# A change to a kernel

A Trainium2 kernel in raw Bass. Each change is traced through the code before it is run; then its result is given, and at the end why.

## The inputs

From the reference program:

~~~python
D_MODEL = 1024
BATCH = 1
SEQ = 512
DEPTH = 1
CHUNK = 64
RWKV_HEADS = 16
RWKV_HEAD_DIM = 64
RWKV_DIM = RWKV_HEADS * RWKV_HEAD_DIM
DECAY_LORA = 64
ICL_LORA = 64
GATE_LORA = 128
RWKV_COLS = 3 * RWKV_DIM + DECAY_LORA + ICL_LORA + GATE_LORA
RWKV_SPLITS = (RWKV_DIM, 2 * RWKV_DIM, 3 * RWKV_DIM, 3 * RWKV_DIM + DECAY_LORA, 3 * RWKV_DIM + DECAY_LORA + ICL_LORA)
GN_EPS = 64e-5
ATT_HQ = 16
ATT_HKV = 4
ATT_GROUP = ATT_HQ // ATT_HKV
ATT_DH = 64
WINDOW = 128
WINDOW_CHUNKS = WINDOW // CHUNK
Q_COLS = ATT_HQ * ATT_DH
KV_COLS = ATT_HKV * ATT_DH
QKV_COLS = Q_COLS + 2 * KV_COLS
N_BRANCH = 2
GATE_COLS = N_BRANCH * D_MODEL
IN_COLS = RWKV_COLS + QKV_COLS + GATE_COLS
D_FF = 2816
CONV_WIDTH = 3
RMS_EPS = 1e-6
NEG_INF = -1e30
kernel_name = 'hybrid_rwkv7_swa_sink_convffn'
_drawn_inputs = setup_inputs
def setup_inputs(seed: int = 0) -> dict:
    key = jax.random.key(seed)
    ks = jax.random.split(key, 32)
    f32 = jnp.float32
    L = DEPTH
    def nrm(k, shape, scale):
        return jax.random.normal(k, shape, f32) * scale
    return {
        'x': nrm(ks[0], (BATCH, SEQ, D_MODEL), 1.0),
        'norm1_g': 1.0 + nrm(ks[1], (L, D_MODEL), 0.05),
        'w_in': nrm(ks[2], (L, D_MODEL, IN_COLS), D_MODEL ** -0.5),
        'rwkv_mu': jax.random.uniform(ks[3], (L, RWKV_COLS), f32),
        'w0': jax.random.uniform(ks[4], (L, RWKV_DIM), f32, -6.0, 0.0),
        'w2': nrm(ks[5], (L, DECAY_LORA, RWKV_DIM), 0.1),
        'a0': nrm(ks[6], (L, RWKV_DIM), 0.5),
        'a2': nrm(ks[7], (L, ICL_LORA, RWKV_DIM), ICL_LORA ** -0.5),
        'g2': nrm(ks[8], (L, GATE_LORA, RWKV_DIM), GATE_LORA ** -0.5),
        'k_k': 0.85 + nrm(ks[9], (L, RWKV_DIM), 0.05),
        'k_a': 1.0 + nrm(ks[10], (L, RWKV_DIM), 0.05),
        'r_k': nrm(ks[11], (L, RWKV_HEADS, RWKV_HEAD_DIM), 0.1),
        'lnx_w': 1.0 + nrm(ks[12], (L, RWKV_DIM), 0.05),
        'lnx_b': nrm(ks[13], (L, RWKV_DIM), 0.02),
        'b_qkv': nrm(ks[14], (L, QKV_COLS), 0.02),
        'attn_sink': nrm(ks[15], (L, ATT_HQ), 1.0),
        'gate_b': nrm(ks[16], (L, GATE_COLS), 0.1),
        'w_proj_a': nrm(ks[17], (L, RWKV_DIM, D_MODEL), RWKV_DIM ** -0.5),
        'w_proj_b': nrm(ks[18], (L, Q_COLS, D_MODEL), Q_COLS ** -0.5),
        'w_out': nrm(ks[19], (L, D_MODEL, D_MODEL), D_MODEL ** -0.5),
        'norm2_g': 1.0 + nrm(ks[20], (L, D_MODEL), 0.05),
        'w_up': nrm(ks[21], (L, D_MODEL, 2 * D_FF), D_MODEL ** -0.5),
        'conv_w': nrm(ks[22], (L, CONV_WIDTH, 2 * D_FF), CONV_WIDTH ** -0.5),
        'conv_b': nrm(ks[23], (L, 2 * D_FF), 0.02),
        'w_down': nrm(ks[24], (L, D_FF, D_MODEL), D_FF ** -0.5),
        'normf_g': 1.0 + nrm(ks[25], (D_MODEL,), 0.05),
    }
def setup_inputs(seed=0):
    import zlib
    import numpy as np
    out = dict(_drawn_inputs(seed))
    spreads = {}
    factors = {'w2': 4.484,
     'k_k': 4.216,
     'k_a': 3.26,
     'lnx_w': 3.757,
     'lnx_b': 8.0,
     'b_qkv': 4.393,
     'attn_sink': 8.0,
     'gate_b': 4.425,
     'conv_b': 4.033}
    for name, (base, spread) in spreads.items():
        noise = np.random.default_rng([zlib.crc32(name.encode()), seed]).standard_normal(out[name].shape)
        drawn = base * np.exp(spread * noise) if base else spread * noise
        out[name] = __import__('jax').numpy.asarray(drawn.astype(out[name].dtype))
    for name, factor in factors.items():
        out[name] = (out[name] * factor).astype(out[name].dtype)
    return out
~~~

## The kernel

This version passes the check below. Parts that the changes do not touch are left out, as marked.

~~~python
from contextlib import ExitStack, contextmanager
import numpy as np
import concourse.bass as bass
from concourse import mybir
F32 = mybir.dt.float32
F32R = mybir.dt.float32r
F16 = mybir.dt.float16
U32 = mybir.dt.uint32
ALU = mybir.AluOpType
ACT = mybir.ActivationFunctionType
AX = mybir.AxisListType.X
P = 128
T = 512
D = 1024
KT = D // P
NT = T // P
C = 128
HD = 64
PAIRS = 8
DFF = 2816
FT = DFF // P
RW = 3328
QKV = 1536
AC = 64
LEVELS = 7
CHUNK_TILE = (1, 3, 5, 7, 9, 11, 13, 15)
RKV_TILES = 17
FILL_BANK = (7, 4, 7)
WARM = 24
HALF_EXP = float(-0.5 * np.exp(-0.5))
NEG = -1e30
RAW, HL = 4, 2
N_AUX, N_QKV, N_RKV, N_GATE, N_PROJ, N_OUT, N_UP = 0, 2, 14, 38, 54, 70, 78
N_FILL = N_RKV + RKV_TILES
FILL_V = N_GATE - N_FILL
# ... lines 36 to 41 stand in the diff
                  ("cw0", 2 * FT), ("cw1", 2 * FT), ("cw2", 2 * FT), ("cb", 2 * FT)):
    PARAMS[_name] = (N_PAR, _n)
    N_PAR += _n
PAR_ROWS = (126, 88, 88)
class Chain:
    def __init__(self, eng, sem):
        self.eng, self.sem, self.base, self.k = eng, sem, 0, 0
    def __call__(self, ins):
        self.k += 1
        ins.then_inc(self.sem, 1)
        self.eng.wait_ge(self.sem, self.base + self.k)
    @contextmanager
    def loop(self, count, per):
        start = self.base + self.k
        with self.eng.Fori(0, count) as i:
            self.base, self.k = i * per + start, 0
            yield i
            assert self.k == per, f"the body uses the chain {self.k} times"
        self.base, self.k = start + count * per, 0
def build(nc, x, norm1_g, w_in, rwkv_mu, w0, w2, a0, a2, g2, k_k, k_a, r_k, lnx_w, lnx_b,
          b_qkv, attn_sink, gate_b, w_proj_a, w_proj_b, w_out, norm2_g, w_up, conv_w,
          conv_b, w_down, normf_g, out):
    with ExitStack() as ctx:
        def sb(name, shape, dt=F32):
            return ctx.enter_context(nc.sbuf_tensor(name, shape, dt))
# ... lines 67 to 86 left out
        eps_col = sb("eps_col", [P, 2])
        sink = sb("sink", [P, 8])
        lora = sb("lora", [P, D])
        g2s = sb("g2s", [P, D])
# ... lines 91 to 95 left out
        stat = sb("stat", [P, 16])
# ... lines 97 to 101 left out
        K = 1024
# ... lines 103 to 115 left out
        XHL, ZR, QR, KVR = 0, 32 * K, 80 * K, 96 * K
# ... lines 117 to 124 left out
        xt = at(ZR, "xt", [P, NT, D])
        junk = at(QR, "junk", [P, D])
# ... lines 127 to 185 left out
        hh = at(ZR, "hh", [P, FT, T], F32R)
        hl = at(ZR + 2 * K * FT, "hl", [P, FT, T], F32R)
        X1 = ZR + 4 * K * FT
        x1 = at(X1, "x1", [P, KT, T])
        sq1 = at(X1 + 16 * K, "sq1", [P, 2, T])
        rs1 = at(X1 + 20 * K, "rs1", [P, T])
        ot = at(X1 + 16 * K, "ot", [P, 2, T])
        junk2 = at(X1 + 22 * K, "junk2", [P, D])
# ... lines 194 to 197 left out
        gf = at(X1 + 26 * K, "gf", [P, D])
        yt = at(XHL, "yt", [P, NT, D])
# ... lines 200 to 203 left out
        ps = [ctx.enter_context(nc.psum_tensor(f"ps{b}", [P, T], F32)) for b in range(8)]
# ... lines 205 to 321 left out
        y_done = sem("y_done")
        y_sum = sem("y_sum")
        y_sq = sem("y_sq")
        y_total = sem("y_total")
        y_rms = sem("y_rms")
        y_inv = sem("y_inv")
        y_gained = sem("y_gained")
        out_ready = [sem(f"out_ready{e}") for e in range(2)]
        stored = sem("stored")
# ... lines 331 to 336 left out
        w_q_v = w_in[0, :, RW:RW + D].rearrange("(k p) (h t c) -> h p k t c", p=P, h=2, c=HD)
        w_k_v = w_in[0, :, RW + D:RW + QKV].rearrange("(k p) (b h t c) -> b h p k t c", p=P, b=2,
                                                      h=2, c=HD)
        x_v = x[0].rearrange("(j p) c -> p j c", p=P)
        out_v = out[0].rearrange("(j p) c -> p j c", p=P)
        def flat(ap):
            return ap.rearrange("p a b -> p (a b)")
# ... lines 344 to 351 left out
        def _(sp):
            def load(n, b, pieces, reuse=True):
                if reuse:
                    sp.wait_ge(w_lo, n - 3)
                for dst, src in pieces:
                    sp.dma_start(dst, src).then_inc(loaded[b], 16)
# ... lines 358 to 360 left out
            def by_col(b, lo, hi):
                return [(raw[:, b, :, 0:HD], lo), (raw[:, b, :, HD:P], hi)]
            for j in range(NT):
                sp.dma_start(xt[:, j, :], x_v[:, j, :]).then_inc(x_in[j], 16)
            for n in range(2):
                load(n, n, by_k(n, w_in_v[:, :, 3 * D + n * P:3 * D + (n + 1) * P]), reuse=False)
            o = PARAMS["bq"][0]
            bq, bk = b_qkv[0][0:D], b_qkv[0][D:QKV]
            bqv = bq.rearrange("(h t d) -> h t d", h=2, d=HD)
            bkv = bk.rearrange("(b h t d) -> b h t d", b=2, h=2, d=HD)
            for h in range(2):
                dst = rows[:, 0, h * HD:(h + 1) * HD]
                sp.dma_start(dst[o:o + 8], bqv[h]).then_inc(rows_in, 16)
                sp.dma_start(dst[o + 8:o + 10], bkv[0][h]).then_inc(rows_in, 16)
                sp.dma_start(dst[o + 10:o + 12], bkv[1][h]).then_inc(rows_in, 16)
# ... lines 376 to 379 left out
            for u in range(4):
                b = (2 + u) % RAW
                kv, g = divmod(u, 2)
                load(N_QKV + 8 + u, b, by_col(b, w_k_v[kv][0][:, :, g, :], w_k_v[kv][1][:, :, g, :]))
            with sp.Fori(0, 6) as i:
# ... lines 385 to 387 left out
            with sp.Fori(0, 4) as i:
                for u in range(4):
                    b = (2 + u) % RAW
                    load(i * 4 + N_GATE + u, b,
                         by_k(b, w_in_v[:, :, RW + QKV:][:, :, bass.ts(i * 4 + u, P)]))
            with sp.Fori(0, 4) as i:
                for u in range(4):
                    b = (2 + u) % RAW
                    cols = bass.ts(i * 2 + u // 2, P)
                    if u % 2:
                        pieces = by_k(b, w_pa_v[:, :, cols])
                    else:
                        pieces = [(raw[0:HD, b], w_pb_v[0][:, :, cols]),
                                  (raw[HD:P, b], w_pb_v[1][:, :, cols])]
                    load(i * 4 + N_PROJ + u, b, pieces)
            with sp.Fori(0, 2) as i:
                for u in range(4):
                    b = (2 + u) % RAW
                    load(i * 4 + N_OUT + u, b, by_k(b, w_out_v[:, :, bass.ts(i * 4 + u, P)]))
            with sp.Fori(0, FT // 2) as i:
                for u in range(4):
                    b = (2 + u) % RAW
                    src = w_up_v[:, :, (u % 2) * DFF:][:, :, bass.ts(i * 2 + u // 2, P)]
                    load(i * 4 + N_UP + u, b, by_k(b, src))
            for u in range(FT):
# ... lines 413 to 426 stand in the diff
            chain = Chain(pool, pool_chain)
            def diagonal(t, value):
                chain(pool.memset(t[:, :], 0.0))
                chain(pool.affine_select(out=t[:, :], in_=t[:, :], compare_op=ALU.not_equal,
                                         fill=value, base=0, pattern=[[-1, P]],
                                         channel_multiplier=1))
            diagonal(ident, 1.0)
            pool.wait_ge(pool_chain, chain.k)
            pool.memset(eps_col[:, 0:1], 1e-6).then_inc(consts, 1)
            for name, src in (("ka", k_a[0]), ("rk", r_k[0].rearrange("h d -> (h d)")),
                              ("lw", lnx_w[0]), ("lb", lnx_b[0])):
                o, n = PARAMS[name]
                pool.dma_start(rows[o:o + n, 0, :], src.rearrange("(n p) -> n p", p=P))\
                    .then_inc(rows_in_pool, 16)
            for i in range(3):
                src = conv_w[0][i].rearrange("(n p) -> n p", p=P)
                dst = rows[(i % 2) * 44:(i % 2) * 44 + 44, 1 + i // 2, :]
                pool.dma_start(dst, src).then_inc(rows_in_pool, 16)
            pool.dma_start(rows[44:88, 2, :], conv_b[0].rearrange("(n p) -> n p", p=P))\
                .then_inc(rows_in_pool, 16)
            chain(pool.memset(notfirst[:, :], 0.0))
            chain(pool.memset(notfirst[:, 0:AC], NEG))
            chain(pool.memset(kb[:, :, 0:AC], 0.0))
            pool.memset(vb[:, :, 0:AC], 0.0).then_inc(consts, 1)
# ... lines 451 to 453 left out
            sv = attn_sink[0].rearrange("(half g ii b) -> b g ii half", half=2, g=2, ii=2)
            for b in range(2):
                for u in range(4):
                    g, ii = divmod(u, 2)
# ... lines 458 to 462 left out
            chain(pool.memset(eps_col[:, 1:2], 64e-5))
# ... lines 464 to 469 left out
            for i, value in enumerate((1.0, 1.0 / HD)):
# ... lines 471 to 499 left out
            def attention_out(c):
                pool.wait_ge(o_done, c + 1)
                cols = slice(c * AC, (c + 1) * AC)
                pool.dma_start(attn[:, :, cols], q[:, :, cols]).then_inc(q_stored, 16)
# ... lines 504 to 570 left out
            pool.dma_start(gf[:, :], normf_g.rearrange("(o n) -> o n", o=1).to_broadcast([P, D]))\
# ... lines 572 to 574 left out
        def _(act):
            chain = Chain(act, act_chain)
            def split(n, b, hb, first=False):
                act.wait_ge(loaded[b], load_values(n, b))
                if not first:
                    act.wait_ge(slot_done, n - 1)
                act.activation(flat(whi[:, hb]), flat(raw[:, b]), ACT.Copy).then_inc(w_hi, 1)
            def split_down(u):
# ... lines 583 to 586 left out
                act.activation(flat(dst[:, u % 2]), flat(raw[:, n % RAW]), ACT.Copy)\
                    .then_inc(w_hi, 1)
            def table(func):
                act.activation(spare[:, :], eps_col[:, 0:1], func)
# ... lines 591 to 596 left out
            table(ACT.Sqrt)
            for j in range(NT):
                if j == 2:
                    act.wait_ge(par_t, 1)
                    act.activation(par[:, 0:KT], ps[7][:, 0:KT], ACT.Copy).then_inc(g1_ready, 1)
                act.wait_ge(x_in[j], 16)
                chain(act.activation(junk[:, :], xt[:, j, :], ACT.Square,
                                     accum_out=stat[:, j:j + 1]))
                if j:
                    lo = 0 if j == 1 else j
                    act.activation(stat[:, 4 + lo:5 + j], stat[:, lo:j + 1], ACT.Sqrt,
                                   scale=1.0 / D, bias=eps_col[:, 0:1]).then_inc(x_sq, 1)
            split(0, 0, 0, first=True)
            act.wait_ge(g1_ready, 1)
            for k in range(KT):
                act.wait_ge(x_t, k + 1)
                act.activation(xh[:, k, :], ps[k][:, :], ACT.Copy,
                               scale=col["g1"][:, k:k + 1]).then_inc(xh_ready, 1)
            split(1, 1, 1, first=True)
            act.wait_ge(par_t, 2)
            act.activation(par[:, KT:N_PAR], ps[7][:, KT:N_PAR], ACT.Copy).then_inc(par_ready, 1)
            def keep(dst, n, bank, mt):
                act.wait_ge(slot_done, n + 1)
                act.activation(dst, ps[bank][:, :], ACT.Copy, scale=omu[:, mt:mt + 1] if
# ... lines 621 to 629 left out
            act.activation(lora_in[HD:P, :], mixed[HD:P, 0, :], ACT.Copy)
            act.activation(lora_g_in[:, :], mixed[:, 1, :], ACT.Sigmoid)
            def biased(dst, n, bank, func, bias):
                act.wait_ge(slot_done, n + 1)
                act.activation(dst, ps[bank][:, :], func, bias=bias).then_inc(ps_free, 1)
# ... lines 635 to 642 left out
            def window(c):
                act.activation(qc[:, :, :], q[:, :, bass.ds(c * AC, AC)], ACT.Copy,
                               scale=HD ** -0.5).then_inc(win_in, 1)
            def values(c):
                act.activation(vc[:, :, :], vb[:, :, bass.ds(c * AC, P)], ACT.Copy)\
                    .then_inc(vwin_in, 1)
            def values_back(c):
                act.wait_ge(vtok_ps, c + 1)
                act.activation(vtok[:, :, :, :],
                               ps[4][:, 0:2 * P].rearrange("p (g h v) -> p g h v", g=2, h=2),
                               ACT.Copy).then_inc(vtok_ready, 1)
            def exponentials(c):
                act.wait_ge(sc_ready, c + 1)
                for u in range(8):
                    act.activation(sc[:, u, :], sc[:, u, :], ACT.Exp, bias=nmx[:, u:u + 1],
                                   accum_out=den[:, u:u + 1])
# ... lines 659 to 662 left out
            def key_square(n):
                act.activation(t2[:, :], z[:, n + 8, :], ACT.Square, scale=pcol("kk", n))\
                    .then_inc(sq_ready, 1)
            def key_norm(n, bank=6):
                act.wait_ge(ss_ps, n + 1)
                act.activation(krow[:, :], ps[bank][:, 0:P], ACT.Sqrt).then_inc(norm_ready, 1)
            def key_norm_back(n, bank=6):
                act.wait_ge(kn_ps, n + 1)
                act.activation(kqn[:, :], ps[bank][:, :], ACT.Copy).then_inc(kqn_ready, 1)
            def decay_tanh(n, bank=6):
                act.wait_ge(lora_ps, n * 2 + 1)
                act.activation(t0[:, :], ps[bank][:, :], ACT.Tanh, scale=0.5,
                               bias=whalf[:, n:n + 1]).then_inc(tanh_ready, 1)
            def rate_tanh(n, bank=5):
                act.wait_ge(lora_ps, n * 2 + 2)
                act.activation(t1[:, :], ps[bank][:, :], ACT.Tanh, scale=0.5,
                               bias=ahalf[:, n:n + 1]).then_inc(tanh_ready, 1)
            def exponentials_of(n):
# ... lines 681 to 683 left out
                act.activation(e[:, :, 0:1], cum[:, :, C // 2 - 1:C // 2], ACT.Exp, scale=-1.0)
                act.activation(em[:, :].unsqueeze(2), cum[:, :, C // 2 - 1:C // 2], ACT.Exp)
                act.activation(ei[:, :], t0[:, :], ACT.Exp, scale=-1.0).then_inc(exps_ready, 1)
                table(ACT.Sqrt)
            def norm_square(d):
                act.wait_ge(out_ps, 2 * d + 2)
                act.activation(ysq[:, :], ps[6][:, :], ACT.Square).then_inc(ysq_ready, 1)
                act.activation(ysb[:, :], ps[6][:, :], ACT.Copy, scale=pcol("lw", d))\
                    .then_inc(y_scaled, 1)
            def deviation(d):
                act.wait_ge(var_ps, d + 1)
                act.activation(yrow[:, :], ps[4][:, 0:P], ACT.Sqrt, bias=eps_col[:, 1:2])\
# ... lines 696 to 708 left out
            def token_copies(n):
# ... lines 710 to 712 left out
                act.activation(flat(btok), ps[0][:, :], ACT.Copy).then_inc(tok_ready, 1)
                act.wait_ge(tok_ps, n * 3 + 3)
                act.activation(flat(ktok), ps[1][:, :], ACT.Copy).then_inc(tok_ready, 1)
            def score_copy(n):
                act.wait_ge(g_ready, n * 8 + 4)
                act.activation(n1[:, :, :, :], gb[:, :, :, 0:C], ACT.Copy).then_inc(n1_ready, 1)
            def hi_part(dst, src, i):
                act.activation(flat(dst[:, 2 * i:2 * i + 2]), flat(src[:, 2 * i:2 * i + 2]),
                               ACT.Copy).then_inc(yh_ready, 1)
            def group(t, g):
                return t[:, 2 * g:2 * g + 2].rearrange("p j h t -> p (j h t)")
            def invert(n, d, following):
                def transposed(lv):
                    for g in range(2):
# ... lines 727 to 729 left out
                        act.activation(dst, src, ACT.Copy).then_inc(x_ready, 1)
                for lv in range(LEVELS):
# ... lines 732 to 734 left out
                    if lv == 2:
                        act.activation(rkones[:, :], headones[:, :], ACT.Copy, scale=pcol("rk", n))\
# ... lines 737 to 750 left out
                for g in range(2):
                    act.wait_ge(r_ps, n * 2 + g + 1)
                    act.activation(v1[:, 2 * g:2 * g + 2].rearrange("p j h t -> p (j h t)"),
                                   ps[2 * g][:, :], ACT.Copy).then_inc(r_ready, 1)
# ... lines 755 to 777 left out
            for t in range(RKV_TILES):
# ... lines 779 to 781 left out
                if t in CHUNK_TILE:
                    c = CHUNK_TILE.index(t)
                    act.wait_ge(pt_ps, c + 1)
                    for g in range(2):
                        act.activation(flat(pt[:, 4 * g:4 * g + 4, :]), ps[5 + g][:, :], ACT.Copy)\
# ... lines 787 to 836 left out
            act.activation(flat(ybh[:, 6:8]), flat(q67), ACT.Copy).then_inc(yh_ready, 1)
            act.activation(yah[:, 6, :], z[:, 6, :], ACT.Copy).then_inc(yh_ready, 1)
# ... lines 839 to 841 left out
            act.activation(flat(gs[:, 0]), flat(gl[:, 0]), ACT.Sigmoid).then_inc(gate_ready, 1)
            weights(N_PROJ + 2)
            act.wait_ge(pair_done, PAIRS)
            act.activation(yah[:, 7, :], z[:, 7, :], ACT.Copy).then_inc(yh_ready, 1)
            def projections(i, first=False):
                for u in range(4):
                    n, m = i * 4 + N_PROJ + u, i * 2 + u // 2
                    if u % 2 == 0 and (u or not first):
                        act.wait_ge(gate_in[u // 2], i * 32 + 32)
                        act.activation(flat(gs[:, u // 2]), flat(gl[:, u // 2]), ACT.Sigmoid)\
                            .then_inc(gate_ready, 1)
                    if u or not first:
                        split(n + 2, u % RAW, u % 2)
                    if u % 2:
                        act.wait_ge(mix_ready, m + 1)
                        act.activation(mh[:, bass.ds(m, 1), :], ta[:, u // 2, :].unsqueeze(1),
                                       ACT.Copy).then_inc(mh_ready, 1)
            def x1_turned(m):
                act.wait_ge(x1_t, m + 1)
                act.activation(x1[:, m, :], ps[4 + m % 2][:, :], ACT.Copy).then_inc(x1t_ready, 1)
            projections(0, first=True)
            with act.Fori(1, 4) as i:
                projections(i)
            for i in range(2):
                for u in range(4):
                    n, m = i * 4 + N_OUT + u, i * 4 + u
                    act.wait_ge(res_ps, m + 1)
                    act.activation(x1[:, m, :], ps[2 + u % 2][:, :], ACT.Copy)\
# ... lines 870 to 876 left out
                    act.activation(sq1[:, 0, :], x1[:, m, :], ACT.Square).then_inc(sq1_ready, 1)
                    act.activation(xnh[:, m, :], x1[:, m, :], ACT.Copy,
                                   scale=col["gn2"][:, m:m + 1]).then_inc(xnh_ready, 1)
                split(i * 4 + N_OUT + 5, 3, 1)
            table(ACT.Sqrt)
            act.wait_ge(tot_ps, 1)
            act.activation(stat[:, 0:NT], ps[2][:, 0:NT], ACT.Sqrt, scale=1.0 / D,
                           bias=eps_col[:, 0:1]).then_inc(rms_ready, 1)
            act.wait_ge(rms_ps, 1)
            act.activation(rs1[:, :], ps[3][:, :], ACT.Copy).then_inc(rs_ready, 1)
            for m in (KT - 2, KT - 1):
                x1_turned(m)
            with act.Fori(0, FT // 2) as i:
                for u in range(4):
                    n, j = i * 4 + N_UP + u, i * 2 + u // 2
                    split(n + 2, u % RAW, u % 2)
                    act.wait_ge(ps_free, n + 1)
                    c, half = (cg, cv)[u % 2], (u % 2) * FT
                    act.activation(c[:, :], sq1[:, u % 2, :], ACT.Identity,
                                   scale=par[:, bass.ds(j + (PARAMS["cw2"][0] + half), 1)],
                                   bias=par[:, bass.ds(j + (PARAMS["cb"][0] + half), 1)])\
                        .then_inc(half_read, 1)
                    act.wait_ge(conv_done, i * 4 + u + 1)
                    if u % 2 == 0:
                        act.activation(cg[:, :], cg[:, :], ACT.Silu).then_inc(silu_ready, 1)
                    else:
                        act.wait_ge(h_ready, j + 1)
                        act.activation(hh[:, bass.ds(j, 1), :], cv[:, :], ACT.Copy)\
                            .then_inc(hh_ready, 1)
            table(ACT.Sqrt)
            for u in range(2, FT):
                split_down(u)
            def rms(j):
                act.activation(stat[:, 4 + j:5 + j], stat[:, j:j + 1], ACT.Sqrt, scale=1.0 / D,
                               bias=eps_col[:, 0:1]).then_inc(y_rms, 1)
            for j in range(NT - 1):
                act.wait_ge(y_sum, 2 * j + 2)
# ... lines 914 to 930 stand in the diff
            def split(n, b, hb, lo=wlo, hi=whi):
                dve.wait_ge(w_hi, n + 1)
                dve.tensor_tensor(flat(lo[:, hb]), flat(raw[:, b]), flat(hi[:, hb]).bitcast(F32),
                                  ALU.subtract).then_inc(w_lo, 1)
            def lo_part(dst, src, hi, s, k):
                dve.tensor_tensor(dst, src, hi.bitcast(F32), ALU.subtract).then_inc(s, k)
            for i, (lo, hi) in enumerate(((0, 2), (2, 3), (3, 4))):
                dve.wait_ge(x_sq, i + 1)
                dve.reciprocal(stat[:, 8 + lo:8 + hi], stat[:, 4 + lo:4 + hi]).then_inc(x_inv, 1)
                dve.wait_ge(x_inv, i + 1)
                for j in range(lo, hi):
                    dve.tensor_scalar(xt[:, j, :], xt[:, j, :], stat[:, 8 + j:9 + j], None,
                                      ALU.mult).then_inc(x_scaled, 1)
            split(0, 0, 0)
            dve.wait_ge(g1_ready, 1)
            for k in range(KT):
                dve.wait_ge(xh_ready, k + 1)
                dve.scalar_tensor_tensor(xl[:, k, :], ps[k][:, :], col["g1"][:, k:k + 1],
                                         xh[:, k, :].bitcast(F32), ALU.mult, ALU.subtract)\
                    .then_inc(xl_ready, 1)
            split(1, 1, 1)
            dve.wait_ge(par_ready, 1)
            dve.tensor_scalar(whalf[:, :], col["w0"], 0.5, None, ALU.mult)
            dve.tensor_scalar(ahalf[:, :], col["a0"], 0.5, None, ALU.mult)
            dve.tensor_scalar(omu[:, :], col["mu"], -1.0, 1.0, ALU.mult, ALU.add)\
                .then_inc(par_ready, 1)
            om = PARAMS["mu"][0]
            def shift(dst, n, bank, mt):
                dve.wait_ge(half_read, n + 1 if isinstance(n, int) and n < 2 else n - (N_RKV - 2) + 1)
                dve.scalar_tensor_tensor(dst[:, 1:T], ps[bank][:, 0:T - 1],
                                         par[:, bass.ds(mt + om, 1)], dst[:, 1:T], ALU.mult,
                                         ALU.add).then_inc(ps_free, 1)
# ... lines 963 to 969 left out
            def maxima(c):
                mask = notfirst[:, bass.ds(c * AC, P)].unsqueeze(1).to_broadcast([P, 4, P])
                dve.wait_ge(scores_ps, 2 * c + 2)
                for half in range(2):
                    last = dve.tensor_tensor(sc[:, half:8:2, :],
                                             ps[2 + half][:, :].rearrange("p (u k) -> p u k", k=P),
                                             mask, ALU.add)
                chain(last)
# ... lines 978 to 982 left out
            def normalise(c):
                dve.wait_ge(exp_done, c + 1)
                chain(dve.tensor_tensor(den[:, :], den[:, :], es[:, :], ALU.add))
# ... lines 986 to 996 left out
            def decays(n):
                dve.wait_ge(tanh_ready, n * 2 + 1)
                chain(dve.tensor_scalar(t0[:, :], t0[:, :], 1.0, HALF_EXP, ALU.add, ALU.mult))
                chain(dve.tensor_tensor_scan(wcum[:, :], notstart[:, :], t0[:, :], 0.0,
                                             ALU.mult, ALU.add))
# ... lines 1002 to 1004 left out
            def prepare(n):
# ... lines 1006 to 1011 left out
                def rates():
                    dve.wait_ge(tanh_ready, n * 2 + 2)
                    chain(dve.tensor_scalar(t1[:, :], t1[:, :], 0.5, 0.5, ALU.mult, ALU.add))
# ... lines 1015 to 1017 left out
                def modified():
                    dve.scalar_tensor_tensor(kmod[:, :], t2[:, :], 1.0, k_p, ALU.add, ALU.mult)\
# ... lines 1020 to 1037 left out
            def value_tokens(n):
# ... lines 1039 to 1041 left out
                chain(dve.tensor_reduce(vsum[:, :], ps[2][:, :].rearrange("p (u v) -> p u v", v=HD), AX,
                                        ALU.add))
                dve.scalar_tensor_tensor(vp[:, :, :].rearrange("p j (h v) -> p (j h) v", v=HD),
# ... lines 1045 to 1047 left out
                                         ALU.add).then_inc(vp_ready, 1)
# ... lines 1049 to 1082 left out
            def with_bonus(d):
                product = tile(d + 8) if d < PAIRS - 1 else bp[:, :]
                chain(dve.scalar_tensor_tensor(ysb[:, :], ysb[:, :], pcol("lb", d), product,
                                               ALU.add, ALU.add))
# ... lines 1087 to 1095 left out
            def invert(n, d, following):
# ... lines 1097 to 1102 left out
                for lv in range(LEVELS):
# ... lines 1104 to 1119 left out
                    if lv:
                        for g in range(2):
# ... lines 1122 to 1124 left out
                            dve.tensor_tensor(yg, low_half(ps[2 * g][:, :], lv), yg, ALU.add)\
# ... lines 1126 to 1146 left out
                for g in range(2):
                    dve.wait_ge(n_ps, n * 2 + g + 1)
                    dve.scalar_tensor_tensor(
                        xf[:, 2 * g:2 * g + 2].rearrange("p j h t -> p (j h t)"),
                        xx[:, 2 * g:2 * g + 2].rearrange("p j h t -> p (j h t)"), 2.0,
                        ps[2 * g][:, :], ALU.mult, ALU.add).then_inc(xf_ready, 1)
            def scan(d, pieces):
                def fill(*place):
                    for piece in pieces.get(place, ()):
                        piece()
                fill("first")
# ... lines 1158 to 1171 left out
            def y_lo(t, i, order):
                dst, src, hi = ((yal, z, yah), (ybl, qb, ybh))[t]
                dve.wait_ge(yh_ready, order + 1)
                lo_part(flat(dst[:, 2 * i:2 * i + 2]), flat(src[:, 2 * i:2 * i + 2]),
                        flat(hi[:, 2 * i:2 * i + 2]), yl_ready, 1)
# ... lines 1177 to 1217 left out
            for n in range(1, PAIRS):
                key, rates, factor, modified, removed, a_tilde, r_tilde, b_hat, k_hat = prepare(n)
                scan(n - 1, {("first",): [key], (0, "u"): [rates], (0, "s"): [factor],
# ... lines 1221 to 1235 left out
            scan(PAIRS - 1, {("first",): [lambda: weights(N_PROJ + 1)],
# ... lines 1237 to 1240 left out
                             (2, "u"): [lambda: y_lo_of(flat(ybl[:, 6:8]), flat(q67),
                                                        flat(ybh[:, 6:8]), 6)],
# ... lines 1243 to 1253 left out
            def projections(i, first=False):
                for u in range(4):
                    n, m = i * 4 + N_PROJ + u, i * 2 + u // 2
                    if u or not first:
                        split(n + 2, u % RAW, u % 2)
                    dve.wait_ge(slot_done, n + 1)
                    if u % 2 == 0:
                        dve.wait_ge(gate_ready, m + 1)
                        dve.tensor_tensor(ta[:, u // 2, :], ps[7 if first and u == 0 else 0][:, :],
                                          gs[:, u // 2, 1, :],
                                          ALU.mult).then_inc(ps_free, 1)
                    else:
# ... lines 1266 to 1268 left out
                        dve.tensor_tensor(ta[:, u // 2, :], ta[:, u // 2, :], gs[:, u // 2, 0, :],
                                          ALU.add).then_inc(mix_ready, 1)
# ... lines 1271 to 1273 left out
            projections(0, first=True)
# ... lines 1275 to 1277 left out
            for i in range(2):
                for u in range(4):
# ... lines 1280 to 1282 left out
                    dve.tensor_tensor(x1[:, m, :], ps[u % 2][:, :], x1[:, m, :], ALU.add)\
# ... lines 1284 to 1288 left out
                    dve.tensor_tensor(rs1[:, :], rs1[:, :], sq1[:, 0, :], ALU.add)\
                        .then_inc(acc_ready, 1)
                    dve.wait_ge(xnh_ready, m + 1)
                    dve.scalar_tensor_tensor(xnl[:, m, :], x1[:, m, :], col["gn2"][:, m:m + 1],
# ... lines 1293 to 1296 left out
            chain(dve.reciprocal(stat[:, 4:8], stat[:, 0:NT]))
            dve.tensor_copy(rs1[:, :].rearrange("p (j c) -> p j c", c=P),
                            stat[:, 4:8].unsqueeze(2).to_broadcast([P, NT, P]))\
                .then_inc(rms_ready, 1)
            dve.wait_ge(rs_ready, 1)
            with chain.loop(FT // 2, 4) as i:
                for u in range(4):
                    n, j = i * 4 + N_UP + u, i * 2 + u // 2
                    c, src, half = (cg, cv)[u % 2], sq1[:, u % 2, :], (u % 2) * FT
# ... lines 1306 to 1310 left out
                    chain(dve.scalar_tensor_tensor(
                        c[:, 1:T], sq1[:, u % 2, 0:T - 1],
                        par[:, bass.ds(j + (PARAMS["cw1"][0] + half), 1)], c[:, 1:T],
                        ALU.mult, ALU.add))
                    dve.scalar_tensor_tensor(
                        c[:, 2:T], sq1[:, u % 2, 0:T - 2],
                        par[:, bass.ds(j + (PARAMS["cw0"][0] + half), 1)], c[:, 2:T],
                        ALU.mult, ALU.add).then_inc(conv_done, 1)
                    if u % 2:
# ... lines 1320 to 1324 left out
                        dve.tensor_tensor(hl[:, bass.ds(j, 1), :], cv[:, :],
                                          hh[:, bass.ds(j, 1), :].bitcast(F32),
                                          ALU.subtract).then_inc(hl_ready, 1)
            dve.wait_ge(gf_in, 16)
            for u in range(2, FT):
                n = N_DOWN + u
                if u in (RESIDENT, RESIDENT + 1):
                    split(n, n % RAW, u % 2, wlx, whx)
                else:
                    split(n, n % RAW, u % 2)
            def added(j, half):
                dve.wait_ge(y_done, 2 * j + half + 1)
                dve.tensor_tensor(
                    yt[:, j, half * T:(half + 1) * T].rearrange("p (m c) -> p m c", c=P),
                    ps[2 * j + half][:, :].rearrange("p (m c) -> p m c", c=P),
                    x1[:, 4 * half:4 * half + 4, j * P:(j + 1) * P], ALU.add).then_inc(y_sum, 1)
            def inverse(j):
                dve.wait_ge(y_rms, j + 1)
                dve.reciprocal(stat[:, 8 + j:9 + j], stat[:, 4 + j:5 + j]).then_inc(y_inv, 1)
                dve.wait_ge(y_inv, j + 1)
            dve.wait_ge(x1t_ready, KT)
            for j in range(NT - 1):
                for half in range(2):
                    added(j, half)
                inverse(j)
# ... lines 1350 to 1368 stand in the diff
                def __init__(self, n, bank, hi, lo, free):
                    self.n, self.bank, self.hi, self.lo, self.free, self.k = n, bank, hi, lo, free, 0
                def __call__(self, count):
                    n, hb, o = self.n, self.n % HL, ps[self.bank][:, :]
                    for _ in range(count):
                        k = self.k
                        if k == 0:
                            pe.wait_ge(w_lo, n + 1)
                            pe.wait_ge(ps_free, self.free)
                        pe.matmul(o, whi[:, hb, k, :], self.hi(k), start=k == 0, stop=False)
                        pe.matmul(o, whi[:, hb, k, :], self.lo(k), start=False, stop=False)
                        ins = pe.matmul(o, wlo[:, hb, k, :], self.hi(k), start=False,
                                        stop=k == KT - 1)
                        if k == KT - 1:
                            ins.then_inc(slot_done, 1)
                        self.k = k + 1
            class Split:
                def __init__(self, n, bank, hi, lo, hi_order, free):
                    self.hb, self.bank, self.src = n % HL, bank, (hi, lo)
                    self.n, self.order, self.free, self.m = n, hi_order, free, 0
                def high(self, count):
                    o, hi = ps[self.bank][:, :], self.src[0]
                    for _ in range(count):
                        k, part = divmod(self.m, 2)
# ... lines 1393 to 1395 left out
                        if part == 0:
                            pe.wait_ge(yh_ready, self.order[k])
                        pe.matmul(o, (whi, wlo)[part][:, self.hb, k, :], hi[:, k, :],
                                  start=self.m == 0, stop=False)
                        self.m += 1
                def low(self, k, last=False):
                    ins = pe.matmul(ps[self.bank][:, :], whi[:, self.hb, k, :], self.src[1][:, k, :],
                                    start=False, stop=last)
                    if last:
                        ins.then_inc(slot_done, 1)
            def product(n, hb, bank, hi, lo, kn=KT, first=True, last=True, tile_n=None, ready=None):
                pe.wait_ge(w_lo, n + 1)
                if first and tile_n is not None:
                    pe.wait_ge(ps_free, tile_n - 1)
                for k in range(kn):
                    if ready:
                        ready(k)
                    pe.matmul(ps[bank][:, :], whi[:, hb, k, :], hi(k), start=first and k == 0,
                              stop=False)
                    pe.matmul(ps[bank][:, :], whi[:, hb, k, :], lo(k), start=False, stop=False)
                    ins = pe.matmul(ps[bank][:, :], wlo[:, hb, k, :], hi(k), start=False,
                                    stop=last and k == kn - 1)
# ... lines 1418 to 1437 left out
            for i, n in enumerate(PAR_ROWS):
# ... lines 1439 to 1446 left out
            def attention_scores(c):
                pe.wait_ge(win_in, c + 1)
                for t in range(0, 8, 2):
                    for half in range(2):
                        hs = slice(half * HD, (half + 1) * HD)
                        ins = pe.matmul(ps[2 + half][:, t // 2 * P:(t // 2 + 1) * P],
# ... lines 1453 to 1468 left out
            def small_products(n, banks=(6, 5)):
                cols = slice(n * P, (n + 1) * P)
                for h in range(2):
                    hs = slice(h * HD, (h + 1) * HD)
                    pe.matmul(ps[banks[h]][:, :], lora[hs, cols], lora_in[hs, :], start=True,
# ... lines 1474 to 1511 left out
            def scores(n, d, fill):
# ... lines 1513 to 1515 left out
                for f in range(0, 8, 2):
# ... lines 1517 to 1525 left out
                    for j in range(j0, j0 + 2):
                        for h in range(2):
                            hs = slice(h * HD, (h + 1) * HD)
# ... lines 1529 to 1543 left out
            def invert(n, d, following, fill):
# ... lines 1545 to 1623 left out
                for h in range(2):
                    hs = slice(h * HD, (h + 1) * HD)
# ... lines 1626 to 1637 left out
            def scan(d, fill):
                heads = [slice(h * HD, (h + 1) * HD) for h in range(2)]
                def output(j, parts):
                    yb = ps[6][:, j * C:(j + 1) * C]
                    for part in parts:
                        for hs, h in zip(heads, range(2)):
                            lhs, rhs = {"v": (vp[:, j, hs], gk[:, j, h, C:2 * C]),
                                        "s": (stm[:, j % 2, hs], ar[:, 1 - d % 2, j, C:2 * C]),
                                        "u": (up[:, j % 2, hs], gb[:, j, h, C:2 * C])}[part]
                            ins = pe.matmul(yb[hs, :], lhs, rhs, start=part == "v", stop=part == "u")
                            if j == NT - 1 and part == "u":
# ... lines 1649 to 1653 left out
                for j in range(NT):
# ... lines 1655 to 1662 left out
                    for h, hs in enumerate(heads):
# ... lines 1664 to 1723 left out
            for t in range(RKV_TILES):
# ... lines 1725 to 1736 left out
                if t - 1 in CHUNK_TILE:
# ... lines 1738 to 1741 left out
                    for u in range(8):
                        if u % 4 == 0:
                            pe.wait_ge(pt_ready, c * 2 + u // 4 + 1)
                        g, ii, half = u // 4, (u // 2) % 2, u % 2
                        o = 4 * g + 2 * ii
                        hs = slice(half * HD, (half + 1) * HD)
                        ins = pe.matmul(ps[7][hs, o * AC:(o + 2) * AC], vtok[:, g, half, :],
# ... lines 1749 to 1802 left out
            def projection(i, u):
                n = i * 4 + N_PROJ + u
                hi, lo = ((ybh, ybl), (yah, yal))[u % 2]
                product(n, u % 2, u % 2, xs(hi), xs(lo), tile_n=n)
# ... lines 1807 to 1810 left out
            def turn_x1(m):
# ... lines 1812 to 1814 left out
                for j in range(NT):
                    ins = pe.transpose(ps[4 + m % 2][:, j * P:(j + 1) * P],
                                       x1[:, m, j * P:(j + 1) * P], ident[:, :])
# ... lines 1818 to 1829 left out
                    if k == 4 and m >= 2:
                        turn_x1(m - 2)
                product(n, u % 2, u % 2, xs(mh), xs(ml), tile_n=n, ready=step)
            first = Tile(N_UP, 0, xs(xnh), xs(xnl), N_UP - 1)
            for k in range(KT):
                if k == 4:
                    pe.wait_ge(acc_ready, 9)
                    for j in range(NT):
                        ins = pe.matmul(ps[2][:, j:j + 1], rs1[:, j * P:(j + 1) * P], ones[:, 0:1],
                                        start=True, stop=True)
                    ins.then_inc(tot_ps, 1)
                pe.wait_ge(xnl_ready, k + 1)
                first(1)
            pe.wait_ge(rms_ready, 2)
            for j in range(NT):
                ins = pe.transpose(ps[3][:, j * P:(j + 1) * P], rs1[:, j * P:(j + 1) * P],
                                   ident[:, :])
            ins.then_inc(rms_ps, 1)
            for m in (KT - 2, KT - 1):
                turn_x1(m)
            def up_tile(i, u):
                n = i * 4 + N_UP + u
                product(n, u % 2, u % 2, xs(xnh), xs(xnl), tile_n=n)
            for u in range(1, 4):
                up_tile(0, u)
# ... lines 1855 to 1869 stand in the diff
            for u in range(RESIDENT):
                pe.wait_ge(w_lo, N_DOWN + u + 1)
                pe.wait_ge(hl_ready, u + 1)
# ... lines 1873 to 1887 stand in the diff
def kernel(**inputs):
    import concourse.bacc as bacc
    from concourse.bass_utils import run_bass_kernel_spmd
    nc = bacc.Bacc("TRN2", target_bir_lowering=False, num_devices=1)
    arrays, args = {}, []
    for name in _INS:
        a = np.ascontiguousarray(inputs[name])
        arrays[f"in_{name}"] = a
        args.append(nc.dram_tensor(f"in_{name}", a.shape, mybir.dt.from_np(a.dtype),
                                   kind="ExternalInput").ap())
    args.append(nc.dram_tensor("out", (1, T, D), F32, kind="ExternalOutput").ap())
    build(nc, *args)
    return run_bass_kernel_spmd(nc, [arrays], core_ids=[0]).results[0]["out"]
~~~

## The check

Each version is built for the chip and then run in the instruction-level simulator with its race detector on. The run must end, and the outputs must be finite and agree with the reference within bounds. A version can fail by a data race, a semaphore race, a deadlock, NaN or inf, wrong values, a read of memory that it has not written, or a refusal by the build. The simulator fills memory that was never written with NaN and refuses most reads of bytes that still belong to an earlier tile. The race detector takes semaphore waits and drains, with what follows from them, as order. Queue order serves between TensorE's matmuls and transposes, except in the row-tile case below; on another engine it does not order a compute instruction's write after an earlier compute instruction's read, whatever the distance. It also counts as data races, when nothing orders them, two engines on one PSUM bank and 32-partition quadrant, reads included; two matmuls from different row tiles of one tiling mode into one bank and quadrant; and two Pool instructions in which different Q7 cores both read or both write the same 16 partitions, the cores being counted from each operand's start partition. A wait on an engine's compute instruction covers its earlier compute instructions. Most reads of SBUF or PSUM bytes last written under another tensor's name are refused, padding included.

## Change 1, to the kernel above

~~~diff
--- before.py
+++ after.py
@@ -36,6 +36,8 @@
 N_DOWN = N_UP + 2 * FT
 N_END = N_DOWN + FT
 RESIDENT = FT - 4
+LAST_COLS = (slice(0, 512), slice(512, 768), slice(768, 1024))
+SEAM = 640
 PARAMS, N_PAR = {}, 0
 for _name, _n in (("g1", 8), ("gn2", 8), ("mu", 26), ("w0", 8), ("a0", 8), ("kk", 8), ("ka", 8),
                   ("rk", 8), ("lw", 8), ("lb", 8), ("bq", 12), ("bg", 16),
@@ -413,14 +415,12 @@
                 b = (2 + u) % RAW
                 load(N_DOWN + u, b, [(flat(raw[:, b, 4 * h:4 * h + 4, :]), w_down_v[u][:, h])
                                      for h in range(2)])
-            h = D // 2
             for j in range(NT - 1):
                 sp.wait_ge(out_ready[0], j + 1)
                 sp.dma_start(out_v[:, j, :], yt[:, j, :]).then_inc(stored, 16)
-            for half in range(2):
-                sp.wait_ge(out_ready[half], (NT, 1)[half])
-                sp.dma_start(out_v[:, NT - 1, half * h:(half + 1) * h], ot[:, half, :])\
-                    .then_inc(stored, 16)
+            for side, cols in enumerate((slice(0, SEAM), slice(SEAM, D))):
+                sp.wait_ge(out_ready[side], (NT, 1)[side])
+                sp.dma_start(out_v[:, NT - 1, cols], flat(ot)[:, cols]).then_inc(stored, 16)
             sp.wait_ge(stored, 16 * (NT + 1))
         @block.gpsimd
         def _(pool):
@@ -914,17 +914,18 @@
                 chain(act.activation(junk2[:, :], yt[:, j, :], ACT.Square,
                                      accum_out=stat[:, j:j + 1]))
                 rms(j)
-            for half in range(2):
-                act.wait_ge(y_sum, 2 * (NT - 1) + 1 + half)
-                act.activation(junk2[:, half * T:(half + 1) * T],
-                               yt[:, NT - 1, half * T:(half + 1) * T], ACT.Square,
-                               accum_out=stat[:, 12 + half:13 + half]).then_inc(y_sq, 1)
+            for part, cols in enumerate(LAST_COLS):
+                act.wait_ge(y_sum, 2 * (NT - 1) + 1 + part)
+                act.activation(junk2[:, cols], yt[:, NT - 1, cols], ACT.Square, scale=D ** -0.5,
+                               accum_out=stat[:, 12 + part:13 + part]).then_inc(y_sq, 1)
+            act.wait_ge(y_sq, 3)
             act.wait_ge(y_total, 1)
-            rms(NT - 1)
+            act.activation(stat[:, 3 + NT:4 + NT], stat[:, 14:15], ACT.Sqrt, bias=stat[:, 15:16])\
+                .then_inc(y_rms, 1)
             act.wait_ge(y_inv, NT)
-            act.wait_ge(y_gained, 2)
-            act.activation(ot[:, 1, :], ot[:, 1, :], ACT.Copy, scale=stat[:, 7 + NT:8 + NT])\
-                .then_inc(out_ready[1], 1)
+            act.wait_ge(y_gained, 3)
+            act.activation(flat(ot)[:, SEAM:D], flat(ot)[:, SEAM:D], ACT.Copy,
+                           scale=stat[:, 7 + NT:8 + NT]).then_inc(out_ready[1], 1)
         @block.vector
         def _(dve):
             chain = Chain(dve, dve_chain)
@@ -1350,19 +1351,25 @@
                 dve.scalar_tensor_tensor(yt[:, j, :], yt[:, j, :], stat[:, 8 + j:9 + j], gf[:, :],
                                          ALU.mult, ALU.mult).then_inc(out_ready[0], 1)
             j = NT - 1
-            for half in range(2):
-                cols = slice(half * T, (half + 1) * T)
-                added(j, half)
-                dve.wait_ge(y_sum, 2 * j + half + 1)
-                dve.tensor_tensor(ot[:, half, :], yt[:, j, cols], gf[:, cols], ALU.mult)\
+            for part, cols in enumerate(LAST_COLS):
+                dve.wait_ge(y_done, 2 * j + part + 1)
+                m0, m1 = cols.start // P, cols.stop // P
+                bank, o = divmod(cols.start, T)
+                dve.tensor_tensor(
+                    yt[:, j, cols].rearrange("p (m c) -> p m c", c=P),
+                    ps[2 * j + bank][:, o:o + (m1 - m0) * P].rearrange("p (m c) -> p m c", c=P),
+                    x1[:, m0:m1, j * P:(j + 1) * P], ALU.add).then_inc(y_sum, 1)
+                if part == 2:
+                    dve.wait_ge(y_sq, 2)
+                    dve.scalar_tensor_tensor(stat[:, 15:16], stat[:, 12:13], eps_col[:, 0:1],
+                                             stat[:, 13:14], ALU.add, ALU.add).then_inc(y_total, 1)
+                dve.wait_ge(y_sum, 2 * j + part + 1)
+                dve.tensor_tensor(flat(ot)[:, cols], yt[:, j, cols], gf[:, cols], ALU.mult)\
                     .then_inc(y_gained, 1)
-            dve.wait_ge(y_sq, 2)
-            dve.tensor_tensor(stat[:, j:j + 1], stat[:, 12:13], stat[:, 13:14], ALU.add)\
-                .then_inc(y_total, 1)
             inverse(j)
-            dve.wait_ge(y_gained, 1)
-            dve.tensor_scalar(ot[:, 0, :], ot[:, 0, :], stat[:, 8 + j:9 + j], None, ALU.mult)\
-                .then_inc(out_ready[0], 1)
+            dve.wait_ge(y_gained, 3)
+            dve.tensor_scalar(flat(ot)[:, 0:SEAM], flat(ot)[:, 0:SEAM], stat[:, 8 + j:9 + j], None,
+                              ALU.mult).then_inc(out_ready[0], 1)
         @block.tensor
         def _(pe):
             class Tile:
@@ -1855,15 +1862,18 @@
             with pe.Fori(1, FT // 2) as i:
                 for u in range(4):
                     up_tile(i, u)
-            def down(u, j, halves, last):
+            HALVES = (slice(0, T), slice(T, D))
+            def down(u, j, pieces, last):
                 hi, lo = (whx, wlx) if u in (RESIDENT, RESIDENT + 1) else (whi, wlo)
                 hi, lo = flat(hi[:, u % 2]), flat(lo[:, u % 2])
                 toks = slice(j * P, (j + 1) * P)
-                for half in halves:
-                    o, cols = ps[2 * j + half][:, :], slice(half * T, (half + 1) * T)
+                for cols in pieces:
+                    bank, first = divmod(cols.start, T)
+                    o = ps[2 * j + bank][:, first:first + cols.stop - cols.start]
                     pe.matmul(o, hh[:, u, toks], hi[:, cols], start=u == 0, stop=False)
                     pe.matmul(o, hl[:, u, toks], hi[:, cols], start=False, stop=False)
-                    ins = pe.matmul(o, hh[:, u, toks], lo[:, cols], start=False, stop=last)
+                    ins = pe.matmul(o, hh[:, u, toks], lo[:, cols], start=False,
+                                    stop=last and cols.stop % T == 0)
                     if last:
                         ins.then_inc(y_done, 1)
                 return ins
@@ -1873,15 +1883,15 @@
                 for j in (1, 2, 3, 0):
                     if u == 0 and j == 0:
                         pe.wait_ge(ps_free, N_DOWN)
-                    ins = down(u, j, (0, 1), False)
+                    ins = down(u, j, HALVES, False)
                 ins.then_inc(slot_done, 1)
             for j in range(NT):
-                for halves in ((0, 1),) if j < NT - 1 else ((0,), (1,)):
+                for pieces in (HALVES,) if j < NT - 1 else [(cols,) for cols in LAST_COLS]:
                     for u in range(RESIDENT, FT):
                         if j == 0:
                             pe.wait_ge(w_lo, N_DOWN + u + 1)
                             pe.wait_ge(hl_ready, u + 1)
-                        down(u, j, halves, u == FT - 1)
+                        down(u, j, pieces, u == FT - 1)
 _INS = ["x", "norm1_g", "w_in", "rwkv_mu", "w0", "w2", "a0", "a2", "g2", "k_k", "k_a", "r_k",
         "lnx_w", "lnx_b", "b_qkv", "attn_sink", "gate_b", "w_proj_a", "w_proj_b", "w_out",
         "norm2_g", "w_up", "conv_w", "conv_b", "w_down", "normf_g"]
~~~

### Trace

1. The hunks, in order.
- Constants: `LAST_COLS` = 0:512, 512:768, 768:1024; `SEAM` = 640.
- SP: the last tile's two stores become `flat(ot)` columns 0:640 and 640:1024; waits on `out_ready[0]`, `out_ready[1]`, `stored` keep their values.
- ACT: three Squares with `scale=D ** -0.5` into `stat` 12, 13, 14; `y_sq` counts to 3; a Sqrt of `stat[:, 14:15]` with bias `stat[:, 15:16]` into `stat` 7; the final Copy covers `ot` 640:1024 after `y_gained` 3.
- DVE: three adds from `ps[6]` and `ps[7]`; `stat` 15 is formed inside part 2; three gains into `ot`; the final scale covers 0:640.
- PE: `down` takes column slices; `stop` only where `cols.stop % T == 0`.
- PE: tile j = 3 runs three pieces, `y_done` counts to 9.

2. PE, resident loop. RESIDENT = 22 − 4 = 18. `HALVES`: `divmod(0, 512)` = (0, 0), `divmod(512, 512)` = (1, 0), so `o` is the whole of `ps[2j]` and `ps[2j+1]`, as before. For j = 3 `start=u == 0` opens banks 6 and 7 at u = 0 over all 512 columns. With `last` False, `stop` is False throughout.

3. PE, tail loop, u = 18..21. For j = 0, 1, 2 `stop = last and True`, and `y_done` reaches 2, 4, 6. For j = 3:
- piece 0:512: `ps[6][:, 0:512]`, stop at u = 21, `y_done` = 7;
- piece 512:768: bank 1, first 0, `ps[7][:, 0:256]`, 12 matmuls, 768 % 512 = 256 so no stop, `y_done` = 8;
- piece 768:1024: bank 1, first 256, `ps[7][:, 256:512]`, 12 matmuls, stop at the last, `y_done` = 9.

Does the narrowing break the accumulation? No matmul here has `start`, since u ≥ 18. The Trainium skill, "PSUM — Partial Sum Buffer", states that a matmul without the first flag adds where the written-bit is set; u = 0 set the bits on all columns of bank 7, and nothing in the printed tail clears them. Shapes: `hi[:, cols]` has 256 columns and `o` has 256. The sums are right.

4. DVE reads of PSUM against those writes. The wait is `dve.wait_ge(y_done, 2 * j + part + 1)` with j = 3: values 7, 8, 9.
- part 0: m0, m1 = 0, 4; reads `ps[6][:, 0:512]` after 7. PE then writes only `ps[7]`, a different bank. Closed by the wait on 7.
- part 1: m0, m1 = 4, 6; bank 1, o = 0; reads `ps[7][:, 0:256]` after 8, on all 128 partitions.
- part 2: m0, m1 = 6, 8; o = 256; reads `ps[7][:, 256:512]` after 9, when PE has finished.

5. Is part 1's read ordered against PE's third piece? The matmul that raises `y_done` to 8 is followed directly by `down(18, 3, (768:1024,), False)`. The only waits in that loop stand under `if j == 0:`, and `down` holds none. So the 12 matmuls into `ps[7][:, 256:512]` wait on nothing from DVE. The DVE add of part 1 waits on 8 only, not on 9. Neither side precedes the other through any semaphore. The columns are disjoint, but both lie in the tensor `ps[7]`, shape [128, 512] fp32 = 2 KiB per partition, one bank, and both cover all four quadrants. The Trainium skill, "PSUM — Partial Sum Buffer", states that a TensorE write and a VectorE read of one bank and quadrant collide even at disjoint columns, and that the guard must go by bank, not by address. The check counts two engines on one bank and quadrant as a data race. In the old code the two pieces of j = 3 were `ps[6]` and `ps[7]`, so each read followed the last write of its bank. The new split leaves an unordered TensorE write and VectorE read on bank 7, whatever the timing.

6. Could a deadlock come earlier? Counts for j = 3: `y_sum` is 6 after j = 0..2, then 7, 8, 9. ACT waits `2 * (NT - 1) + 1 + part` = 7, 8, 9. DVE in part 2 increments `y_sum` to 9, then waits `y_sq` ≥ 2, which needs only `y_sum` 7 and 8. `y_total` = 1 follows. ACT waits `y_sq` 3 (its own), `y_total` 1, raises `y_rms` to 4; `inverse(3)` waits 4 and raises `y_inv` from 3 to 4 = NT. `y_gained` reaches 3 before `inverse(j)` in DVE order. `out_ready[0]` reaches 4, `out_ready[1]` 1, `stored` 5 × 16 = 80 = 16·(NT+1). Every wait is reachable.

7. Semaphore ambiguity. `y_done` is raised by PE only; `y_sum`, `y_total`, `y_gained`, `y_inv`, `out_ready[0]` by DVE only; `y_sq`, `y_rms`, `out_ready[1]` by ACT only. `stored` is waited at its full count. Each threshold has one meeting increment.

8. `stat` columns. `stat` is [128, 16], so 14 and 15 are in range. 12 and 13 are written by Squares 0 and 1 and read by DVE after `y_sq` 2. 14 is written by Square 2 and read by ACT after `act.wait_ge(y_sq, 3)`. 15 is written by DVE and read as bias after `y_total` 1. 7 is written by the Sqrt and read by the reciprocal after `y_rms` 4; 11 is read after `y_inv` 4 on both engines. `eps_col[:, 0:1]` was written by Pool at the start; the DVE follows ACT's earlier `rms` through `y_rms`, and ACT's wait on `consts` is in left-out lines.

9. Arithmetic. Square of x·D^-0.5 sums to Σx²/D per part. `stat15` = (s12 + eps) + s13, and Sqrt(s14 + stat15) = sqrt(mean + 1e-6), the same quantity as `rms`. `x1[:, m0:m1, 384:512]` has shapes [128, 4, 128], [128, 2, 128], [128, 2, 128], matching the rearranged `yt` and PSUM slices. The `scalar_tensor_tensor` has two SBUF tensors and a pointer scalar, all starting at partition 0.

10. `ot` and `junk2`. `flat(ot)` is [128, 1024]; the gains write 0:512, 512:768, 768:1024, each after its own `y_sum` wait for the `yt` read. DVE scales 0:640 and ACT scales 640:1024, disjoint SBUF bytes, both after `y_gained` 3. Each store waits on the engine that scaled its columns, and together they cover 0:1024. The three Squares write disjoint `junk2` columns, after `chain` covered the j = 2 Square. ACT and DVE both only read `yt[:, 3, cols]` after the add.

11. Weighing. The operands are legal, the counts close, and the values would be right. The one fault is step 5: DVE's read of `ps[7][:, 0:256]` after `y_done` 8 and PE's matmuls into `ps[7][:, 256:512]` have no ordering and share bank and quadrants. It lies in the program's structure, so it holds on every schedule. A lesser possibility is an objection to reading a bank before its `stop`; the printed lines do not show such a check. The forecast is a data race, as a PSUM bank conflict on `ps[7]`.

Verdict before the run: it fails with a data race (chance of passing: 4 in 100).

### Result

The version failed with a data race.

~~~text
PsumBankConflict: PSUM bank conflict (core 0): DVE READ(ps7) and the earlier PE WRITE(ps7) both use PSUM bank 7, partitions 0-31, and nothing orders them: the earlier instruction is PE instruction #6008 and engine DVE is only synchronized with PE instructions through #5996.
Prior Instruction I-10171 :  PE Matmult out=[dt.float32@ps7_set+256:[[512, 128], [1, 256]]] in=[dt.float32r@wlo_set+1792:[[2048, 128], [1, 256]], dt.float32r@hh_115_set+11136:[[11264, 128], [1, 128]]] start_tensor_calc=False stop_tensor_calc=True tile_size=(128, 128) tile_position=(0, 0)  update:S[y_done]++1
Current Instruction I-4295 : DVE TensorTensor wait:S[y_done]>=8 out=[dt.float32@yt_127_set+3584:[[4096, 128], [1, 256]]] in=[dt.float32@ps7_set:[[512, 128], [1, 256]], dt.float32@x1_117_set+2432:[[4096, 128], [512, 2], [1, 128]]] op=AluOpType.add  update:S[y_sum]++1
~~~

## Trying a fix

Step 5 of the trace found it: the DVE add waiting for `y_done` 8 reads `ps7` columns 0:256, while PE #6008 writes from `ps7+256`; DVE is synchronized only through PE #5996, exactly 12 matmuls earlier. PE's third piece must wait for that read, `y_sum` 8; this keeps the three parts.

~~~diff
--- before.py
+++ after.py
@@ -1888,4 +1888,6 @@
             for j in range(NT):
                 for pieces in (HALVES,) if j < NT - 1 else [(cols,) for cols in LAST_COLS]:
+                    if pieces[0] == LAST_COLS[2]:
+                        pe.wait_ge(y_sum, 2 * j + 2)
                     for u in range(RESIDENT, FT):
                         if j == 0:
~~~

At j = 3 the wait is for `y_sum` 8, raised by part 1's add after `y_done` 8, so no cycle forms. The increment to 9 needs `y_done` 9 and therefore follows the new wait. Bank 6 is never written after `y_done` 7. The remaining risk is a check, hidden until now, on reading `ps7` columns 0:256 without their own `stop`, or a fault in the new `stat` chain; the trace found neither. Chance of passing: 86 in 100.

The patched version stopped with an error in the simulator.

~~~text
RuntimeError: Attempt to read from psum tensor ps7 but that data is in the middle of an accumulation group. 
~~~

### A second try, on top of the first

The bank conflict on `ps7` is gone; another fault now shows. Part 1's add reads `ps[7][:, 0:256]` after `y_done` 8. The group was opened at u = 0 over 512 columns, and the change's `stop=last and cols.stop % T == 0` gives False for 512:768, since 768 % 512 = 256. Only piece 768:1024 stops, and the new `pe.wait_ge(y_sum, 2 * j + 2)` holds it back until after the read. A stop on piece 512:768 would leave matmuls without `start` after it. A repair must close the bank once, before either read. So PE uses `HALVES`, while the DVE keeps three parts, the last two both after `y_done` 8.

~~~diff
--- before.py
+++ after.py
@@ -1353,5 +1353,5 @@
             j = NT - 1
             for part, cols in enumerate(LAST_COLS):
-                dve.wait_ge(y_done, 2 * j + part + 1)
+                dve.wait_ge(y_done, 2 * j + min(part, 1) + 1)
                 m0, m1 = cols.start // P, cols.stop // P
                 bank, o = divmod(cols.start, T)
@@ -1887,7 +1887,5 @@
                 ins.then_inc(slot_done, 1)
             for j in range(NT):
-                for pieces in (HALVES,) if j < NT - 1 else [(cols,) for cols in LAST_COLS]:
-                    if pieces[0] == LAST_COLS[2]:
-                        pe.wait_ge(y_sum, 2 * j + 2)
+                for pieces in (HALVES,) if j < NT - 1 else [(cols,) for cols in HALVES]:
                     for u in range(RESIDENT, FT):
                         if j == 0:
~~~

`y_done` ends at 8, and the DVE waits for 7, 8, 8, so no wait lacks its count. Each half ends at a multiple of 512, so its last matmul stops the whole bank; both reads of `ps7` follow PE's last write. The three Squares, `SEAM`, and the `y_sum`, `y_sq` and `y_gained` counts stay. What remains is a fault in the `stat` chain or the values that the earlier stops hid; that risk looks small. Chance of passing: 94 in 100.

The patched version passed the check.

The run confirms both faults gone in the simulator; the patched version was not run on a chip. The patch cures them, giving up PE's split of bank 7 and the overlap of part 1's add with the last 12 matmuls. Two "must"s say more than the runs show: for the race, part 1 waiting for `y_done` 9 also orders the pair, and whether other `stop` placements pass was not run. "the trace found neither" leaves out that step 11 named "reading a bank before its `stop`" as a lesser possibility. "Only piece 768:1024 stops" holds for `ps[7]`; piece 0:512 stops `ps[6]`.

## Why change 1 failed

The deciding rule is in the Trainium skill, "PSUM — Partial Sum Buffer": two engines on one bank and quadrant must be ordered, even at disjoint columns. Before the change each piece of the last tile was a whole bank, so each wait covered that bank's last write.

The second fault has a rule of its own: the simulator refuses a read of PSUM data whose accumulation group is still open. Before the change the last matmul of each piece carried `stop=last` over the whole bank, ahead of its `y_done` increment. That refusal is the simulator's: the same page states that `last_mm` has no observable effect and that the hardware allows a synchronised read of a partial sum.

The first fault would likely harm a run on the chip: by that page, such accesses, when they overlap in time, raise `PSUM_COLLISION` and mostly give the reader wrong data. The overlap is likely, as the matmuls follow at once; not run on a chip.

The trace in hindsight. Step 5 decided the first run and holds. Step 11's lesser possibility, an objection to reading a bank before its `stop`, proved real: with the race ordered, the first try ended on exactly that, so step 11's "The one fault is step 5" was too narrow. Step 3 had already noted that piece 512:768 gets no stop. Step 8 rested on left-out lines for ACT's wait on `consts` before `eps_col` is read; the patched version keeps the DVE read of it and passes. The `stat`, Sqrt and `ot` lines of steps 8 to 10 also stand unchanged there and pass.

To carry over. When a change splits a matmul output into column pieces so that VectorE or ScalarE can read an early piece, map each piece to its PSUM bank and check that every TensorE write to that bank and quadrant is ordered before or after the read, not only the writes to its own columns. Then check that a `stop` has closed the columns read, since the simulator refuses a read of an open accumulation group.
